# A change to a kernel

A Trainium2 kernel in raw Bass. Each change is traced through the code before it is run; then its result is given, and at the end why.

## The inputs

From the reference program:

~~~python
D_MODEL = 1024
BATCH = 1
SEQ = 1024
DEPTH = 2
DEC_BATCH = 8
DEC_SEQ = 4
PAST_LEN = 8192
PAGE_SIZE = 128
N_MIXERS = 2
BRANCH = D_MODEL
HEAD_DIM = 128
N_HEADS = BRANCH // HEAD_DIM
HEAD_DK = HEAD_DIM
HEAD_DV = HEAD_DIM
CONV_W = 3
HGRN_CHUNK = 64
N_CONV_LAYERS = (DEPTH + 1) // 2
N_HGRN_LAYERS = DEPTH // 2
RMS_EPS = 1e-6
LOG_F_FLOOR = -20.0
kernel_name = "hybrid_shortconv_hgrn2_decode_step"
_drawn_inputs = setup_inputs
def setup_inputs(seed: int = 0) -> dict:
    key = jax.random.key(seed)
    ks = jax.random.split(key, 11)
    E = BRANCH
    return {
        "x_prompt": jax.random.normal(ks[0], (BATCH, SEQ, D_MODEL), jnp.float32),
        "x_sample": jax.random.normal(ks[1], (DEC_BATCH, DEC_SEQ, D_MODEL), jnp.float32),
        "state_conv": jax.random.normal(ks[2], (N_CONV_LAYERS, DEC_BATCH, CONV_W - 1, E), jnp.float32),
        "state_hgrn": 0.5 * jax.random.normal(ks[3], (N_HGRN_LAYERS, DEC_BATCH, N_HEADS, HEAD_DK, HEAD_DV), jnp.float32),
        "norm_pre": 1.0 + 0.05 * jax.random.normal(ks[4], (DEPTH, D_MODEL), jnp.float32),
        "w_in": jax.random.normal(ks[5], (DEPTH, D_MODEL, 4 * E), jnp.float32) * D_MODEL ** -0.5,
        "conv_w": jax.random.normal(ks[6], (N_CONV_LAYERS, CONV_W, E), jnp.float32) * CONV_W ** -0.5,
        "hgrn_lb_logits": 0.5 * jax.random.normal(ks[7], (N_HGRN_LAYERS, E), jnp.float32),
        "hgrn_onorm": 1.0 + 0.05 * jax.random.normal(ks[8], (N_HGRN_LAYERS, HEAD_DV), jnp.float32),
        "w_out": jax.random.normal(ks[9], (DEPTH, E, D_MODEL), jnp.float32) * E ** -0.5,
        "norm_post": 1.0 + 0.05 * jax.random.normal(ks[10], (DEPTH, D_MODEL), jnp.float32),
    }
def setup_inputs(seed=0):
    import zlib
    import numpy as np
    out = dict(_drawn_inputs(seed))
    spreads = {}
    factors = {}
    for name, (base, spread) in spreads.items():
        noise = np.random.default_rng([zlib.crc32(name.encode()), seed]).standard_normal(out[name].shape)
        drawn = base * np.exp(spread * noise) if base else spread * noise
        out[name] = __import__('jax').numpy.asarray(drawn.astype(out[name].dtype))
    for name, factor in factors.items():
        out[name] = (out[name] * factor).astype(out[name].dtype)
    return out
~~~

## The kernel

This version passes the check below. Parts that the changes do not touch are left out, as marked.

~~~python
from contextlib import ExitStack
import concourse.bass as bass
from concourse import mybir
F32 = mybir.dt.float32
F32R = mybir.dt.float32r
U8 = mybir.dt.uint8
ALU = mybir.AluOpType
ACT = mybir.ActivationFunctionType
AX = mybir.AxisListType
P = 128
D = 1024
KT = D // P
NP = 1024
NB, NS = 8, 4
NSAMP = NB * NS
T = NP + NSAMP
CH = T // 3
NCH = 3
CK = NP // P
EPS = 1e-6
F_FLOOR = 2.061153622438558e-09
QSCALE = float(P) ** -0.5
B4 = 4
LEVELS = (4, 8, 16, 32, 64)
TT = CK + 1
HALF = D // 2
ORDER2 = (4, 0, 5, 1, 6, 2, 8, 3, 7)
PARTS = 4
class Events:
    def __init__(self, sem, names):
        self.sem, self.names = sem, list(names)
        self.index = {n: k for k, n in enumerate(self.names)}
        self.cursor = 0
    def now(self, name):
        assert self.names[self.cursor % len(self.names)] == name, (name, self.names[self.cursor % len(self.names)])
        self.cursor += 1
        return self.sem
    def at(self, round_, name):
        return round_ * len(self.names) + self.index[name] + 1
def build(nc, x_prompt, x_sample, state_conv, state_hgrn, norm_pre, w_in, conv_w, lb_logits, onorm,
          w_out, norm_post, y_prompt, y_sample, conv_p, conv_s, hgrn_p, hgrn_s):
    ctx = ExitStack()
    with ctx:
        def sb(name, shape, dt=F32):
            return ctx.enter_context(nc.sbuf_tensor(name, shape, dt))
        def sem(name):
            return ctx.enter_context(nc.semaphore(name))
        REG = 2 * KT * T
# ... lines 49 to 52 left out
        def halves(reg):
            return [reg[:, i * KT * T:(i + 1) * KT * T].rearrange("p (k t) -> p k t", k=KT) for i in range(2)]
        def wout_tile(reg, m):
            if m < 2:
                return [wsplit[:, m, i].rearrange("p k c -> p (k c)") for i in range(2)]
            at = 2 * (m - 2) * D
            return [reg[:, at + i * D:at + (i + 1) * D] for i in range(2)]
        ident = sb("ident", [P, P])
        cst = sb("cst", [P, 65])
        PRE, POST, CW, LBL, ONRM = 0, 2 * KT, 4 * KT, 7 * KT, 8 * KT
        lb = sb("lb", [P, 2, KT])
        eps = sb("eps", [P, 1])
# ... lines 65 to 68 left out
        ARENA = 11744
        arena = sb("arena", [P, ARENA])
        class Plan:
            def __init__(self, at=0):
                self.at = at
            def take(self, n):
                self.at += n
                assert self.at <= ARENA, self.at
                return arena[:, self.at - n:self.at]
        pl = Plan()
        st_x = [pl.take(D) for _ in range(3)]
# ... lines 80 to 84 left out
        st_lb = pl.take(4 * KT).rearrange("p (a k) -> p a k", a=4)
# ... lines 86 to 91 left out
        UL = 2 + NP
# ... lines 93 to 112 left out
        def rows_at(at):
            return arena[:, at:at + D]
# ... lines 115 to 120 left out
        def o_part(i, half):
            rows = (wraw[:, 0].rearrange("p k c -> p (k c)"), wraw[:, 1].rearrange("p k c -> p (k c)"), r_q, r_vr)[i]
            return rows[:, half * HALF:(half + 1) * HALF]
        bank = [ctx.enter_context(nc.psum_tensor(f"bank{i}", [P, 512], F32)) for i in range(8)]
        x1_dram = nc.dram_tensor("x1_scratch", (T, D), F32, kind="Internal").ap()
        x_in = [sem(f"x_in{i}") for i in range(3)]
        vec_in, cst_in = sem("vec_in"), sem("cst_in")
        w_in_s = [sem(f"w_loaded{i}") for i in range(2)]
        w_hi, w_lo = sem("w_hi"), sem("w_lo")
        proj_done = sem("proj_done")
        bank_free = [sem(f"bank_free{i}") for i in range(3)]
        pool_ev = Events(sem("pool_ev"), ["id0", "id"] + [f"m{m}{s}" for m in LEVELS if m < 64 for s in "abc"]
                         + ["b0", "b1", "b2", "d0", "d1", "d2", "qb0"])
        S_AN = Events(sem("start_act_norm"), ["sq", "sd"])
        S_AT = Events(sem("start_act_split"), ["hi"])
        S_DN = Events(sem("start_dve_norm"), ["rs", "xn"])
        S_DT = Events(sem("start_dve_split"), ["ta", "tb"])
        S_LO = Events(sem("start_dve_lo"), ["lo"])
        S_PE = Events(sem("start_pe"), ["ta", "tb"])
        K_PE, K_DVE, K_ACT = sem("const_pe"), sem("const_dve"), sem("const_act")
        C_ACT = Events(sem("conv_act"), ["g0", "g1", "g2", "h0", "h1", "h2"])
        C_DVE = Events(sem("conv_dve"), ["st", "cw", "a0", "a1", "a2", "last", "o0", "o1", "o2", "l0", "l1", "l2"])
        tail_pe, tail_act = sem("state_pe"), sem("state_act")
        y_done, w_used, part_done, part_moved = sem("y_done"), sem("w_out_used"), sem("part_done"), sem("part_moved")
        A_PO = Events(sem("out_act"), ["s0", "s1", "sd1", "sq", "sd2"])
        V_PO = Events(sem("out_dve"), ["ms", "rs", "t0", "t1", "x1", "rs2", "xn"])
        P_TR = Events(sem("turn_pe"), ["ta", "tb"])
        V_TR = Events(sem("turn_dve"), ["ga", "gb", "lo"])
        A_TR = Events(sem("turn_act"), ["hi"])
        A_P2 = Events(sem("out2_act"), ["s0", "s1", "sd1"])
        V_P2 = Events(sem("out2_dve"), ["ms", "rs", "t0", "t1", "x"])
        V_Y = Events(sem("out2_sum"), ["y0", "y1"])
        q_sig, z_sig = sem("q_sig"), sem("z_sig")
        PR = Events(sem("rec_pe"), ["vt", "dg", "L4", "kst", "L8", "os", "L16", "us", "L32", "L64",
                                    "kt", "u", "o0", "o1"])
        VR = Events(sem("rec_dve"), ["lb", "qc", "k", "fa", "f", "tt", "rf", "rt", "q0", "q2", "q3", "k0", "k2", "k3",
# ... lines 157 to 159 left out
        AR = Events(sem("rec_act"), ["vt", "kts", "os", "sqs", "kt", "sq0", "sq1", "sd", "sds"])
# ... lines 161 to 169 left out
        def wsrc(w, col):
            return w[:, bass.ds(col, P)].rearrange("(k p) c -> p k c", p=P)
        def emptied(n):
            return n + 1
        def bank_use(n):
            return n - KT
        MID = 6.5
        SPLIT_OUT = {3: (1, 2), 4: (3,), 5: (4,), 6: (5,), 7: (6,), 8: (7,)}
        def rows_of(i):
            return P if i < CK else NSAMP
        FIRST = ((0, 0), (0, 1), (1, 0), (1, 1), (0, 2), (1, 2), (2, 0), (2, 1), (2, 2))
        block = ctx.enter_context(nc.Block())
        @block.sync
        def _(sp):
            def load_w(n, src, slot, half, guard=True):
                if guard:
                    sp.wait_ge(w_lo, n - 1)
                sp.dma_start(wraw[:, slot], src).then_inc(w_in_s[slot], 16)
            for src, row, n in ((norm_pre, PRE, 2), (norm_post, POST, 2), (conv_w[0], CW, 3), (lb_logits, LBL, 1)):
                sp.dma_start(st_vec[row:row + n * KT, :], src.rearrange("l (k p) -> (l k) p", p=P)).then_inc(vec_in, 16)
            sp.dma_start(st_vec[ONRM:ONRM + 1, :], onorm).then_inc(vec_in, 16)
            sp.dma_start(st_row[0:2 * NB, :], state_conv[0].rearrange("b w c -> (b w) c")).then_inc(cst_in, 16)
            for i in range(9):
                r = P if i < 8 else NSAMP
                if i >= 3:
                    sp.wait_ge(S_DN.sem, S_DN.at(i - 3, "xn"))
                src = x_prompt[0, i * P:(i + 1) * P, :] if i < 8 else x_sample.rearrange("b s d -> (b s) d")
                sp.dma_start(st_x[i % 3][0:r, :], src).then_inc(x_in[i % 3], 16)
                if i == 2:
                    load_w(0, wsrc(w_in[0], 0), 0, 0, False)
                    load_w(1, wsrc(w_in[0], 2 * D), 1, 0, False)
            COL0 = (0, 2 * D, D, 3 * D)
            for t in (2, 3):
                load_w(t, wsrc(w_in[0], COL0[t]), t % 2, 1)
            with sp.Fori(1, KT) as j:
                for t in range(4):
                    load_w(j * 4 + t, wsrc(w_in[0], j * P + COL0[t]), t % 2, None)
            def wrows(w, k):
                return w[k * P:(k + 1) * P, :].rearrange("p (k c) -> p k c", k=KT)
            def x_rows(i, out):
                p, s = (y_prompt, y_sample) if out else (x_prompt, x_sample)
                return p[0, i * P:(i + 1) * P, :] if i < CK else s.rearrange("b s d -> (b s) d")
            def load_x(i):
                if i >= 3:
                    sp.wait_ge(V_PO.sem, V_PO.at(i - 3, "xn"))
                    sp.wait_ge(stored[i % 3], 16 * (i // 3))
                sp.dma_start(o_x[i % 3][0:rows_of(i), :], x_rows(i, False)).then_inc(xr_in[i % 3], 16)
            for k in range(KT):
                load_w(NW1 + k, wrows(w_out[0], k), k % 2, None)
# ... lines 219 to 226 left out
            QC, FC, VC, ZC = 0, D, 2 * D, 3 * D
            for i in range(TT):
                if i == 0:
                    for first in range(3):
# ... lines 231 to 233 left out
                sp.wait_ge(V_PO.sem, V_PO.at(i, "x1"))
                sp.dma_start(x1_dram[i * P:i * P + rows_of(i), :], o_x[i % 3][0:rows_of(i), :]).then_inc(stored[i % 3], 16)
                if i + 3 < TT:
                    load_x(i + 3)
            load_w(NW2 + 2, wsrc(w_in[1], FC), 0, None)
# ... lines 239 to 249 left out
            def load_x1(n):
                i = ORDER2[n]
                if n >= 3:
                    sp.wait_ge(stored[n % 3], 48 + 16 * (n // 3))
                sp.dma_start(o_x[n % 3][0:rows_of(i), :], x1_dram[i * P:i * P + rows_of(i), :]).then_inc(xr_in[n % 3], 16)
            load_x1(0)
            sp.dma_start(o_g, norm_post[1:2, :].broadcast_to([P, D])).then_inc(g_in, 16)
            load_x1(1)
            load_x1(2)
            for n in range(TT):
                i = ORDER2[n]
                sp.wait_ge(V_P2.sem, V_P2.at(n, "x"))
                sp.dma_start(x_rows(i, True), o_x[n % 3][0:rows_of(i), :]).then_inc(stored[n % 3], 16)
                if n + 3 < TT:
                    load_x1(n + 3)
# ... lines 265 to 300 left out
            def spread_v(h):
                pool.wait_ge(VR.sem, VR.at(h, "vs"))
                pool.tensor_tensor(r_kt[0:NSAMP, 0:NB * P].rearrange("p (b v) -> p b v", b=NB),
                                   r_vt[0:NSAMP, CK * P:].unsqueeze(1).broadcast_to([NSAMP, NB, P]),
                                   bmask[0:NSAMP, :].unsqueeze(2).broadcast_to([NSAMP, NB, P]),
                                   ALU.mult).then_inc(pool_rec, 1)
# ... lines 307 to 310 left out
        def _(pe):
# ... lines 312 to 320 left out
            mm.then_inc(K_PE, 1)
            pe.wait_ge(K_DVE, 2)
            pairs = ((3, 4), (5, 6))
            def turn_input(i):
                r = rows_of(i)
                pe.wait_ge(S_DN.sem, S_DN.at(i, "xn"))
                if i >= 2:
                    pe.wait_ge(S_DT.sem, S_DT.at(i - 2, "tb"))
                for half in range(2):
                    for k in range(4):
                        kk = half * 4 + k
                        mm = nc.tensor.transpose(bank[pairs[i % 2][half]][:, k * P:k * P + r],
                                                 st_n[i % 2][0:r, kk * P:(kk + 1) * P], ident[0:r, 0:r])
                    mm.then_inc(S_PE.now("ta" if half == 0 else "tb"), 1)
            def group(b, w, src, c, use, mid=None):
                pe.wait_ge(bank_free[b], emptied(use))
                for k in range(KT):
                    if mid and k == KT // 2:
                        mid()
                    rhs = [s[:, k, c * CH:(c + 1) * CH] for s in src]
                    for i, (wi, hi) in enumerate(((0, 0), (1, 0), (0, 1))):
                        mm = nc.tensor.matmul(bank[b][:, 0:CH], w[wi][:, k, :], rhs[hi],
                                              start=(k == 0 and i == 0), stop=(k == KT - 1 and i == 2))
                mm.then_inc(proj_done, 1)
            def slot(i):
                return [wsplit[:, i, 0], wsplit[:, i, 1]]
            h0, o0 = halves(reg_a), halves(reg_b)
            START = {4: (0, 0), 5: (1, 0), 7: (0, 1), 8: (1, 1)}
# ... lines 349 to 358 left out
            def conv_tiles(j, tiles):
                for t in tiles:
                    pe.wait_ge(w_lo, j * 4 + t + 1)
                    for c in range(NCH):
                        group(c, slot(t % 2), h0, c, j * 4 + t)
# ... lines 364 to 373 left out
            def products(k, halves_, w, src, i, start, stop):
                r = rows_of(i)
                for side, terms in ((0, (0, 1)), (1, (0,))):
                    for b, half in halves_:
                        for wi in terms:
                            mm = nc.tensor.matmul(bank[b][0:r, :], src[side][:, k, i * P:i * P + r],
                                                  w[wi][:, half * HALF:(half + 1) * HALF],
                                                  start=(start and side == 0 and wi == 0), stop=(stop and side == 1))
                return mm
            def turn_rows(i):
                r = rows_of(i)
                pe.wait_ge(V_PO.sem, V_PO.at(i, "xn"))
                if i:
                    pe.wait_ge(V_TR.sem, V_TR.at(i - 1, "gb"))
                for half, name in enumerate(("ta", "tb")):
                    for k in range(4):
                        kk = half * 4 + k
                        mm = nc.tensor.transpose(bank[6 + half][:, k * P:k * P + r],
                                                 o_n[i % 2][0:r, kk * P:(kk + 1) * P], ident[0:r, 0:r])
                    mm.then_inc(P_TR.now(name), 1)
# ... lines 394 to 404 left out
            TURN = {(3, 3): 0, (4, 3): 1, (4, 7): 2, (5, 7): 3, (6, 3): 4, (6, 7): 5, (7, 7): 6, (8, 7): 7}
# ... lines 406 to 417 left out
            def tokens(c, n=P):
                return slice(c * P, c * P + n)
            def level(h, m):
                b = bank[3 + LEVELS.index(m) % 2]
                if m == 64:
                    for c in range(CK):
                        mm = nc.tensor.matmul(b[0:64, c * 64:(c + 1) * 64], r_K[:, tokens(c, 64)],
                                              r_Q[:, c * P + 64:(c + 1) * P], start=True, stop=True)
                else:
                    for c in range(CK):
                        rhs = r_Q[:, tokens(c)].rearrange("p (b two r) -> p b two r", two=2, r=m)[:, :, 1, :]
                        mm = nc.tensor.matmul(b[:, c * 64:(c + 1) * 64].rearrange("p (b r) -> p b r", r=m),
                                              r_K[:, tokens(c)], rhs, start=True, stop=True)
                mm.then_inc(PR.now(f"L{m}"), 1)
            def turn_output(h):
                pe.wait_ge(VR.sem, VR.at(h, "ons"))
                for c in range(CK):
                    nc.tensor.transpose(bank[5 + c // 4][:, tokens(c % 4)], r_kt[:, tokens(c)], ident[:, :])
                nc.tensor.transpose(bank[7][:, 256:256 + NSAMP], r_kt[0:NSAMP, CK * P:],
                                    ident[0:NSAMP, 0:NSAMP]).then_inc(ot_done, 1)
# ... lines 438 to 506 left out
            def tile(n, s, use):
                pe.wait_ge(w_lo, n + 1)
                for c in range(NCH):
                    yield lambda c=c, mid=None: group(c, slot(s), h1, c, use, mid)
# ... lines 511 to 518 left out
            def iteration(j, last):
                base = NW2 - 1 + 4 * j
                for t in range(4):
                    runs = list(tile(base + t, (1 + t) % 2, bank_use(base + t)))
                    for c in range(NCH):
                        runs[c](mid=(lambda: rec(j - 1, MID, last)) if 3 * t + c == 7 else None)
                        rec(j - 1, 3 * t + c, last)
# ... lines 526 to 528 left out
            def part(n, ks):
                if ks[0] == 0:
                    if n >= NCH:
                        pe.wait_ge(part_moved, n - 2)
                    else:
                        pe.wait_ge(bank_free[n], emptied(bank_use(NW3)))
                for k in ks:
                    mm = products(k, ((n % 3, n % 2),), wout_tile(reg_b, k), o1, n // 2, k == 0, k == KT - 2)
                if ks[-1] == KT - 2:
                    mm.then_inc(part_done, 1)
            def first_parts(*ks):
                for k in ks:
                    pe.wait_ge(w_lo, NW3 + k + 1)
                    if k == 0:
                        pe.wait_ge(o_lo, KT - 1)
                    for n in range(NCH):
                        part(n, (k,))
            others = tuple(range(KT - 1))
            FILL = {4: (0, 1), 5: (2,), 6: (3,), 7: (4,), 8: (5, 6)}
# ... lines 548 to 567 left out
                    pe.wait_ge(o_rdy, KT)
                if i >= PARTS:
                    for k in range(KT - 1):
                        products(k, where, wout_tile(reg_b, k), o1, i, k == 0, False)
                if n == 0:
                    pe.wait_ge(o_lo, KT)
                    pe.wait_ge(w_lo, NW3 + KT)
                products(KT - 1, where, wout_tile(reg_b, KT - 1), o1, i, i < PARTS, True).then_inc(y_done, 1)
        @block.scalar
        def _(act):
            A = nc.scalar.activation
            def split_hi(s, half, used, dst=None):
                act.wait_ge(w_in_s[s], half * 16)
                act.wait_ge(proj_done, used)
                A(wsplit[:, s, 0] if dst is None else dst, wraw[:, s], ACT.Copy).then_inc(w_hi, 1)
            act.wait_ge(K_DVE, 3)
            A(st_lb[:, 1], st_lb[:, 0], ACT.Exp).then_inc(K_ACT, 1)
            def normalise(i):
                r = P if i < 8 else NSAMP
                act.wait_ge(x_in[i % 3], 16 * (i // 3 + 1))
                if i:
                    act.wait_ge(S_AN.sem, S_AN.at(i - 1, "sq"))
                A(st_scr[0:r, :], st_x[i % 3][0:r, :], ACT.Square,
                  accum_out=small[0:r, i:i + 1]).then_inc(S_AN.now("sq"), 1)
                act.wait_ge(S_AN.sem, S_AN.at(i, "sq"))
                A(small[0:r, 16 + i:17 + i], small[0:r, i:i + 1], ACT.Sqrt, bias=eps[0:r, :],
                  scale=1.0 / D).then_inc(S_AN.now("sd"), 1)
            def move_v(c):
                act.wait_ge(proj_done, 2 * c + 1)
                A(c_v[:, c * CH:(c + 1) * CH], bank[c][:, 0:CH], ACT.Copy).then_inc(bank_free[c], 1)
            normalise(0)
            for i in range(9):
                r = P if i < 8 else NSAMP
                if i < 8:
                    normalise(i + 1)
                if i in (5, 8):
                    move_v((0, 1)[i == 8])
                act.wait_ge(S_DT.sem, S_DT.at(i, "tb"))
                A(halves(reg_a)[0][:, :, i * P:i * P + r], st_t[i % 2].rearrange("p (k t) -> p k t", k=KT)[:, :, 0:r],
                  ACT.Copy).then_inc(S_AT.now("hi"), 1)
                if i in (2, 3):
                    split_hi(i - 2, 1, 0)
            move_v(2)
            act.wait_ge(S_LO.sem, S_LO.at(8, "lo"))
            def conv_tiles(j, first=False):
                for t in range(1 if first else 0, 4):
                    n3 = 12 * j + 3 * t
                    split_hi((t + 1) % 2, j * 2 + ((t + 1) // 2 + 1), n3 + 1)
                    if t == 0:
                        for c in range(NCH):
                            act.wait_ge(proj_done, n3 + (c + 1))
                            A(c_v[:, c * CH:(c + 1) * CH], bank[c][:, 0:CH], ACT.Copy).then_inc(bank_free[c], 1)
                    if t == 3:
                        for c in range(NCH):
                            act.wait_ge(proj_done, n3 + (c + 1))
                            A(c_g[:, c * CH:(c + 1) * CH], bank[c][:, 0:CH], ACT.Sigmoid).then_inc(C_ACT.now(f"g{c}"), 1)
                        for c in range(NCH):
                            act.wait_ge(C_DVE.sem, C_DVE.at(j, f"o{c}"))
                            A(reg_b[:, bass.ds(j * T + c * CH, CH)], c_o[:, c * CH:(c + 1) * CH],
                              ACT.Copy).then_inc(C_ACT.now(f"h{c}"), 1)
# ... lines 628 to 633 left out
            def square(src, dst, ev, name, col, r):
                A(dst[0:r, :], src, ACT.Square, accum_out=small[0:r, col:col + 1]).then_inc(ev.now(name), 1)
            def col(n, what):
                return 8 * (n % 2) + ("a", "b", "ms", "sd", "rs", "ms2", "sd2", "rs2").index(what)
            def root(n, src, dst, r, scale=1.0 / D):
                return A(small[0:r, col(n, dst):col(n, dst) + 1], small[0:r, col(n, src):col(n, src) + 1], ACT.Sqrt,
                         bias=eps[0:r, :], scale=scale)
            def squares_y(i):
                r = rows_of(i)
                if i >= 2:
                    act.wait_ge(P_TR.sem, P_TR.at(i - 2, "tb"))
                act.wait_ge(y_done, i + 1)
                for half in range(2):
                    square(bank[2 * (i % 3) + half][0:r, :], o_n[i % 2][:, half * HALF:(half + 1) * HALF], A_PO,
                           f"s{half}", col(i, "ab"[half]), r)
            def turned_hi(i):
                r = rows_of(i)
                act.wait_ge(V_TR.sem, V_TR.at(i, "gb"))
                A(halves(reg_b)[0][:, :, i * P:i * P + r], o_tr[i % 2].rearrange("p (k t) -> p k t", k=KT)[:, :, 0:r],
                  ACT.Copy).then_inc(A_TR.now("hi"), 1)
# ... lines 654 to 658 left out
            squares_y(0)
            for i in range(TT):
                r = rows_of(i)
                act.wait_ge(V_PO.sem, V_PO.at(i, "ms"))
                root(i, "ms", "sd", r).then_inc(A_PO.now("sd1"), 1)
# ... lines 664 to 676 left out
            def turn_hi(h):
                act.wait_ge(o_rdy, h + 1)
                A(reg_a[:, bass.ds(h * T, T)], r_o, ACT.Copy).then_inc(o_hi, 1)
            states = r_s.rearrange("p (b v) -> p b v", b=NB)
            def rec(h, s, last):
                if s == 1:
                    if last is None:
                        act.wait_ge(V_TR.sem, V_TR.at(TT - 1, "lo"))
                    else:
                        act.wait_ge(sp_out, h * 16)
# ... lines 687 to 710 left out
                elif s == 10:
# ... lines 712 to 714 left out
                    act.wait_ge(VR.sem, VR.at(h, "r1"))
                    A(small[:, 16:16 + CK], small[:, 0:CK], ACT.Sqrt, bias=eps[:, :], scale=1.0 / P).then_inc(AR.now("sd"), 1)
                    A(small[0:NSAMP, 16 + CK:17 + CK], small[0:NSAMP, CK:CK + 1], ACT.Sqrt, bias=eps[0:NSAMP, :],
                      scale=1.0 / P).then_inc(AR.now("sds"), 1)
# ... lines 719 to 736 left out
            for n, (i, c) in enumerate(FIRST):
                if n == 6:
                    for k in range(3):
                        act.wait_ge(stored[k], 48)
                    act.wait_ge(V_TR.sem, V_TR.at(TT - 1, "lo"))
                evac("qvf"[i], c, G_IN2 + n + 1, None)
                if n == 4:
# ... lines 744 to 746 left out
            def iteration(j, last):
                for t, kind in enumerate("qzvf"):
                    for c in range(NCH):
                        if c == 0:
                            split_hi(t % 2, 2 * j + (NW2 + t) // 2 + 1, G_IN2 - 3 + 3 * t + 12 * j)
                        evac(kind, c, G_IN2 - 3 + 3 * t + c + 1 + 12 * j, j - 1)
                        rec(j - 1, 3 * t + c, last)
# ... lines 754 to 756 left out
            def move_parts(first, last):
                for n in range(first, last):
                    act.wait_ge(part_done, n + 1)
                    A(o_part(n // 2, n % 2), bank[n % 3][:, :], ACT.Copy).then_inc(part_moved, 1)
            def split_out(k):
                split_hi(k % 2, (NW3 + k) // 2 + 1, G_OUT2, wout_tile(reg_b, k)[0].rearrange("p (k c) -> p k c", k=KT))
# ... lines 763 to 777 left out
            def squares_2(n):
                i = ORDER2[n]
                r = rows_of(i)
                if n >= 2:
                    act.wait_ge(V_P2.sem, V_P2.at(n - 2, "ms"))
                    act.wait_ge(A_P2.sem, A_P2.at(n - 2, "s1"))
                act.wait_ge(y_done, TT + n + 1)
                for half in range(2):
                    if i < PARTS:
                        act.wait_ge(V_Y.sem, V_Y.at(i, f"y{half}"))
                    src = o_part(i, half) if i < PARTS else bank[2 * (n % 4) + half]
                    square(src[0:r, :], o_n[n % 2][:, half * HALF:(half + 1) * HALF], A_P2,
                           f"s{half}", col(n, "ab"[half]), r)
            for n in range(TT):
                r = rows_of(ORDER2[n])
                squares_2(n)
                act.wait_ge(V_P2.sem, V_P2.at(n, "ms"))
                root(n, "ms", "sd", r).then_inc(A_P2.now("sd1"), 1)
        @block.vector
        def _(dve):
            V = nc.vector
            def split_lo(count, s, dst=None, hi=None):
                dve.wait_ge(w_hi, count)
                d, h = (wsplit[:, s, 1], wsplit[:, s, 0]) if dst is None else (dst, hi)
                V.tensor_tensor(d, wraw[:, s], h.bitcast(F32), ALU.subtract).then_inc(w_lo, 1)
            V.memset(eps[:, :], EPS)
            dve.wait_ge(K_PE, 1)
            V.tensor_copy(cst[:, :], bank[7][:, 0:65]).then_inc(K_DVE, 1)
            dve.wait_ge(K_PE, 2)
            V.tensor_copy(c_st, bank[6][:, 0:KT * 16]).then_inc(K_DVE, 1)
            dve.wait_ge(K_DVE, 2)
            V.tensor_tensor(st_lb[:, 0], cst[:, LBL:LBL + KT], cst[:, LBL:LBL + KT], ALU.subtract).then_inc(K_DVE, 1)
            dve.wait_ge(K_ACT, 1)
            V.reciprocal(st_lb[:, 2], st_lb[:, 1]).then_inc(K_DVE, 1)
            dve.wait_ge(K_DVE, 4)
            V.tensor_tensor(st_lb[:, 3], st_lb[:, 1], st_lb[:, 2], ALU.mult).then_inc(K_DVE, 1)
            dve.wait_ge(K_DVE, 5)
            V.tensor_tensor(lb[:, 0], st_lb[:, 3], st_lb[:, 3], ALU.subtract).then_inc(K_DVE, 1)
            dve.wait_ge(K_DVE, 6)
            V.tensor_scalar(lb[:, 1], lb[:, 0], -1.0, 1.0, ALU.mult, ALU.add).then_inc(K_DVE, 1)
            def normalise(i):
                r = P if i < 8 else NSAMP
                dve.wait_ge(S_AN.sem, S_AN.at(i, "sd"))
                V.reciprocal(small[0:r, 32 + i:33 + i], small[0:r, 16 + i:17 + i]).then_inc(S_DN.now("rs"), 1)
                dve.wait_ge(S_DN.sem, S_DN.at(i, "rs"))
                if i >= 2:
                    dve.wait_ge(S_PE.sem, S_PE.at(i - 2, "tb"))
                V.tensor_scalar(st_n[i % 2][0:r, :], st_x[i % 3][0:r, :], small[0:r, 32 + i:33 + i], None,
                                ALU.mult).then_inc(S_DN.now("xn"), 1)
            h_hi, h_lo = halves(reg_a)
            def start_lo(i):
                r = P if i < 8 else NSAMP
                dve.wait_ge(S_AT.sem, S_AT.at(i, "hi"))
                V.tensor_tensor(h_lo[:, :, i * P:i * P + r], st_t[i % 2].rearrange("p (k t) -> p k t", k=KT)[:, :, 0:r],
                                h_hi[:, :, i * P:i * P + r].bitcast(F32), ALU.subtract).then_inc(S_LO.now("lo"), 1)
            normalise(0)
            for i in range(9):
                r = P if i < 8 else NSAMP
                if i < 8:
                    normalise(i + 1)
                dst = st_t[i % 2].rearrange("p (k t) -> p k t", k=KT)
                if i >= 2:
                    dve.wait_ge(S_LO.sem, S_LO.at(i - 2, "lo"))
                for half, name in enumerate(("ta", "tb")):
                    dve.wait_ge(S_PE.sem, S_PE.at(i, name))
                    src = bank[((3, 4), (5, 6))[i % 2][half]][:, :].rearrange("p (k t) -> p k t", k=4)[:, :, 0:r]
                    g = cst[:, PRE + 4 * half:PRE + 4 * half + 4].unsqueeze(2).broadcast_to([P, 4, r])
                    V.tensor_tensor(dst[:, 4 * half:4 * half + 4, 0:r], src, g, ALU.mult).then_inc(S_DT.now(name), 1)
                if i:
                    start_lo(i - 1)
                if i in (3, 4):
                    split_lo(i - 2, i - 3)
            start_lo(8)
            dve.wait_ge(pool_ev.sem, pool_ev.at(0, "qb0"))
            for i, m in enumerate(LEVELS[:-1]):
                V.tensor_copy(masks[m][:, :], st_ms[:, 64 * i:64 * i + 64])
            V.memset(c_u[:, 0:2], 0.0)
            us = c_u[:, UL:].rearrange("p (b s) -> p b s", b=NB)
            accs = c_acc[:, NP:].rearrange("p (b s) -> p b s", b=NB)
            def conv_tiles(j, first=False):
                for t in range(4):
                    n3 = 12 * j + 3 * t
                    if t or not first:
                        split_lo(4 * j + (t + 2), (t + 1) % 2)
                    if t == 0:
                        V.tensor_copy(us[:, :, 0:2], c_st[:, bass.ds(j * 2 * NB, 2 * NB)]
                                      .rearrange("p (b w) -> p b w", b=NB)).then_inc(C_DVE.now("st"), 1)
                        for w in range(3):
                            ins = V.tensor_copy(c_w[:, w:w + 1], cst[:, bass.ds(j + CW + w * KT, 1)])
                        ins.then_inc(C_DVE.now("cw"), 1)
                    if t == 1:
                        for c in range(NCH):
                            dve.wait_ge(proj_done, 2 * c + 2 if first else n3 + (c + 1))
                            dve.wait_ge(bank_free[c], emptied(4 * j + 1))
                            a, b = c * CH, min((c + 1) * CH, NP)
                            ins = V.tensor_tensor(c_u[:, 2 + a:2 + b], bank[c][:, 0:b - a], c_v[:, a:b], ALU.mult)
                            if c == NCH - 1:
                                ins = V.tensor_tensor(us[:, :, 2:], bank[c][:, b - a:CH].rearrange("p (b s) -> p b s", b=NB),
                                                      c_v[:, b:].rearrange("p (b s) -> p b s", b=NB), ALU.mult)
                            ins.then_inc(bank_free[c], 1)
                        dve.wait_ge(C_DVE.sem, C_DVE.at(j, "cw"))
                        for c in range(NCH):
                            dve.wait_ge(bank_free[c], emptied(4 * j + 2))
                        V.tensor_scalar(c_acc[:, 0:NP], c_u[:, 0:NP], c_w[:, 0:1], None, ALU.mult)
                        V.tensor_scalar(accs, us[:, :, 0:NS], c_w[:, 0:1], None, ALU.mult).then_inc(C_DVE.now("a0"), 1)
                        for w in (1, 2):
                            dve.wait_ge(C_DVE.sem, C_DVE.at(j, f"a{w - 1}"))
                            V.scalar_tensor_tensor(c_acc[:, 0:NP], c_u[:, w:w + NP], c_w[:, w:w + 1], c_acc[:, 0:NP],
                                                   ALU.mult, ALU.add)
                            V.scalar_tensor_tensor(accs, us[:, :, w:w + NS], c_w[:, w:w + 1], accs, ALU.mult,
                                                   ALU.add).then_inc(C_DVE.now(f"a{w}"), 1)
                        V.tensor_copy(c_last[:, bass.ds(j * 18, 2)], c_u[:, NP:NP + 2])
                        V.tensor_copy(c_last[:, bass.ds(j * 18 + 2, 16)].rearrange("p (b w) -> p b w", b=NB),
                                      us[:, :, NS:]).then_inc(C_DVE.now("last"), 1)
                    if t == 2:
                        dve.wait_ge(C_DVE.sem, C_DVE.at(j, "a2"))
                        for c in range(NCH):
                            dve.wait_ge(proj_done, n3 + (c + 1))
                            cols = slice(c * CH, (c + 1) * CH)
                            V.tensor_tensor(c_acc[:, cols], bank[c][:, 0:CH], c_acc[:, cols], ALU.mult).then_inc(bank_free[c], 1)
                    if t == 3:
                        for c in range(NCH):
                            dve.wait_ge(C_ACT.sem, C_ACT.at(j, f"g{c}"))
                            cols = slice(c * CH, (c + 1) * CH)
                            V.tensor_tensor(c_g[:, cols], bank[c][:, 0:CH], c_g[:, cols], ALU.mult).then_inc(bank_free[c], 1)
                            dve.wait_ge(bank_free[c], emptied(4 * j + 4))
                            V.tensor_tensor(c_o[:, cols], c_acc[:, cols], c_g[:, cols], ALU.mult).then_inc(C_DVE.now(f"o{c}"), 1)
                        for c in range(NCH):
                            dve.wait_ge(C_ACT.sem, C_ACT.at(j, f"h{c}"))
                            V.tensor_tensor(reg_b[:, bass.ds(KT * T + c * CH + j * T, CH)], c_o[:, c * CH:(c + 1) * CH],
                                            reg_b[:, bass.ds(j * T + c * CH, CH)].bitcast(F32),
                                            ALU.subtract).then_inc(C_DVE.now(f"l{c}"), 1)
            conv_tiles(0, True)
            with dve.Fori(1, KT) as j:
                conv_tiles(j)
            def col(n, what, r):
                at = 8 * (n % 2) + ("a", "b", "ms", "sd", "rs", "ms2", "sd2", "rs2").index(what)
                return small[0:r, at:at + 1]
            def scaled_y(n, r, V_ev, A_ev, sources, x_ready):
                dve.wait_ge(A_ev.sem, A_ev.at(n, "s1"))
                V.tensor_tensor(col(n, "ms", r), col(n, "a", r), col(n, "b", r), ALU.add).then_inc(V_ev.now("ms"), 1)
                dve.wait_ge(A_ev.sem, A_ev.at(n, "sd1"))
                V.reciprocal(col(n, "rs", r), col(n, "sd", r)).then_inc(V_ev.now("rs"), 1)
                dve.wait_ge(V_ev.sem, V_ev.at(n, "rs"))
                for half in range(2):
# ... lines 923 to 928 left out
            def turned(i):
                r = rows_of(i)
                dst = o_tr[i % 2].rearrange("p (k t) -> p k t", k=KT)
                if i >= 2:
                    dve.wait_ge(A_TR.sem, A_TR.at(i - 2, "hi"))
                    dve.wait_ge(V_TR.sem, V_TR.at(i - 2, "lo"))
                for half, (name, g_name) in enumerate((("ta", "ga"), ("tb", "gb"))):
                    dve.wait_ge(P_TR.sem, P_TR.at(i, name))
                    src = bank[6 + half][:, :].rearrange("p (k t) -> p k t", k=4)[:, :, 0:r]
                    first = PRE + KT + 4 * half
                    g = cst[:, first:first + 4].unsqueeze(2).broadcast_to([P, 4, r])
                    V.tensor_tensor(dst[:, 4 * half:4 * half + 4, 0:r], src, g, ALU.mult).then_inc(V_TR.now(g_name), 1)
            def turned_lo(i):
                r = rows_of(i)
                hh, hl = halves(reg_b)
                dve.wait_ge(A_TR.sem, A_TR.at(i, "hi"))
                V.tensor_tensor(hl[:, :, i * P:i * P + r], o_tr[i % 2].rearrange("p (k t) -> p k t", k=KT)[:, :, 0:r],
                                hh[:, :, i * P:i * P + r].bitcast(F32), ALU.subtract).then_inc(V_TR.now("lo"), 1)
            for k in range(1, KT):
                hi, lo = [w.rearrange("p (k c) -> p k c", k=KT) for w in wout_tile(reg_a, k)]
                split_lo(NW1 + k + 1, k % 2, lo, hi)
            dve.wait_ge(g_in, 16)
            for i in range(TT):
# ... lines 952 to 958 left out
                dve.wait_ge(A_PO.sem, A_PO.at(i, "sd2"))
                V.reciprocal(col(i, "rs2", r), col(i, "sd2", r)).then_inc(V_PO.now("rs2"), 1)
                dve.wait_ge(V_PO.sem, V_PO.at(i, "rs2"))
                V.tensor_scalar(o_n[i % 2][0:r, :], o_x[i % 3][0:r, :], col(i, "rs2", r), None,
# ... lines 963 to 970 left out
            def pairs(ap, m):
                v = ap.rearrange("p (b two r) -> p b two r", two=2, r=m)
                return v[:, :, 0, :], v[:, :, 1, :]
# ... lines 974 to 996 left out
            def every(ap, n, i):
                return ap.rearrange("p (b n) -> p b n", n=n)[:, :, i]
            def prepare(h):
                V.tensor_copy(lbh[:, :].unsqueeze(2), lb[:, :, bass.ds(h, 1)]).then_inc(VR.now("lb"), 1)
                for c in range(NCH):
                    dve.wait_ge(bank_free[c], emptied(bank_use(NW2) + 3 + 4 * h))
                V.tensor_copy(r_Q, r_q).then_inc(VR.now("qc"), 1)
                dve.wait_ge(VR.sem, VR.at(h, "lb"))
                V.tensor_scalar(r_K, r_kr, lbh[:, 1:2], None, ALU.mult).then_inc(VR.now("k"), 1)
                V.tensor_scalar(r_f, r_f, lbh[:, 1:2], lbh[:, 0:1], ALU.mult, ALU.add).then_inc(VR.now("fa"), 1)
                dve.wait_ge(VR.sem, VR.at(h, "fa"))
                V.tensor_scalar(r_f, r_f, F_FLOOR, None, ALU.max).then_inc(VR.now("f"), 1)
                dve.wait_ge(VR.sem, VR.at(h, "f"))
                V.tensor_tensor(r_tt[:, :], every(r_f, 2, 0), every(r_f, 2, 1), ALU.mult).then_inc(VR.now("tt"), 1)
            def gate(h):
                dve.wait_ge(ot_done, h + 1)
                for a, b, src in ((0, 512, bank[5][:, :]), (512, NP, bank[6][:, :]), (NP, T, bank[7][:, 256:256 + NSAMP])):
                    ins = V.scalar_tensor_tensor(r_o[:, a:b], src, cst[:, ONRM:ONRM + 1], r_g[:, a:b], ALU.mult, ALU.mult)
                ins.then_inc(o_rdy, 1)
            def turn_lo(h):
                dve.wait_ge(o_hi, h + 1)
                V.tensor_tensor(reg_a[:, bass.ds(h * T + KT * T, T)], r_o, reg_a[:, bass.ds(h * T, T)].bitcast(F32),
                                ALU.subtract).then_inc(o_lo, 1)
            def rec(h, s, last):
                inv_f = r_am[:, 0:T // 2].rearrange("p (b two) -> p b two", two=2)
                inv_t = r_am[:, T // 2:3 * T // 4]
                if s == 0:
                    if last is not None:
                        gate(last)
                    dve.wait_ge(VR.sem, VR.at(h, "tt"))
                    V.reciprocal(inv_f, r_f.rearrange("p (b n) -> p b n", n=B4)[:, :, 1:3]).then_inc(VR.now("rf"), 1)
                    V.reciprocal(inv_t, every(r_tt[:, :], 2, 1)).then_inc(VR.now("rt"), 1)
                elif s == 1:
                    dve.wait_ge(VR.sem, VR.at(h, "rt"))
# ... lines 1031 to 1061 left out
                elif s == 7:
# ... lines 1063 to 1069 left out
                    for half, name in enumerate(("sn0", "snew")):
                        V.tensor_tensor(r_s[:, half * 512:(half + 1) * 512], r_s[:, half * 512:(half + 1) * 512],
                                        bank[5 + half][:, :], ALU.add).then_inc(VR.now(name), 1)
                    level(h, 64)
                elif s == 9:
# ... lines 1075 to 1086 left out
                elif s == 10:
                    for half in range(2):
                        dve.wait_ge(AR.sem, AR.at(h, f"sq{half}"))
                        V.tensor_reduce(small[:, 4 * half:4 * half + 4], r_sq[:, half * 512:(half + 1) * 512]
                                        .rearrange("p (c v) -> p c v", c=4), AX.X, ALU.add).then_inc(VR.now(f"r{half}"), 1)
                    dve.wait_ge(AR.sem, AR.at(h, "sd"))
                    V.reciprocal(small[:, 32:32 + CK], small[:, 16:16 + CK]).then_inc(VR.now("rs"), 1)
                    dve.wait_ge(AR.sem, AR.at(h, "sds"))
                    V.reciprocal(small[0:NSAMP, 32 + CK:33 + CK], small[0:NSAMP, 16 + CK:17 + CK]).then_inc(VR.now("rss"), 1)
                    dve.wait_ge(VR.sem, VR.at(h, "rss"))
                    for half in range(2):
# ... lines 1098 to 1103 left out
            def evac(kind, c, j):
                sig, buf = (q_sig, r_q) if kind == "q" else (z_sig, r_g)
                cols = slice(c * CH, (c + 1) * CH)
                dve.wait_ge(sig, 3 * j + (c + 1))
                V.scalar_tensor_tensor(buf[:, cols], buf[:, cols], QSCALE if kind == "q" else 1.0, bank[c][:, 0:CH],
                                       ALU.mult, ALU.mult).then_inc(bank_free[c], 1)
# ... lines 1110 to 1115 left out
            def iteration(j, last):
                prepare(j - 1)
                for t, kind in enumerate("qzvf"):
                    for c in range(NCH):
                        if kind == "q":
                            evac("q", c, j)
                        elif kind == "z":
                            evac("z", c, j - 1)
                        rec(j - 1, 3 * t + c, last)
                        if c == 0:
                            split_lo(4 * j + (NW2 + t + 1), t % 2)
# ... lines 1127 to 1141 left out
            for n, i in enumerate(ORDER2):
# ... lines 1143 to 1146 left out
                if i < PARTS:
                    dve.wait_ge(y_done, TT + n + 1)
                    dve.wait_ge(part_moved, 2 * i + 2)
                    for half in range(2):
                        V.tensor_tensor(o_part(i, half), o_part(i, half), sources[half][:, :],
                                        ALU.add).then_inc(V_Y.now(f"y{half}"), 1)
                    sources = [o_part(i, half) for half in range(2)]
                scaled_y(n, r, V_P2, A_P2, sources, 48 + 16 * (n // 3 + 1)).then_inc(V_P2.now("x"), 1)
_INS = ["x_prompt", "x_sample", "state_conv", "state_hgrn", "norm_pre", "w_in", "conv_w", "hgrn_lb_logits",
        "hgrn_onorm", "w_out", "norm_post"]
_OUTS = [(1, NP, D), (NB, NS, D), (1, 1, 2, D), (1, NB, 2, D), (1, 1, KT, P, P), (1, NB, KT, P, P)]
def kernel(**inputs):
# ... lines 1159 to 1163 left out
    for name in _INS:
        a = _np.ascontiguousarray(inputs[name])
        arrays[f"in_{name}"] = a
        args.append(nc.dram_tensor(f"in_{name}", a.shape, F32, kind="ExternalInput").ap())
    for i, shape in enumerate(_OUTS):
        args.append(nc.dram_tensor(f"out_{i}", shape, F32, kind="ExternalOutput").ap())
# ... lines 1170 to 1173 left out
~~~

## The check

Each version is built for the chip and then run in the instruction-level simulator with its race detector on. The run must end, and the outputs must be finite and agree with the reference within bounds. A version can fail by a data race, a semaphore race, a deadlock, NaN or inf, wrong values, a read of memory that it has not written, or a refusal by the build. The simulator fills memory that was never written with NaN and refuses most reads of bytes that still belong to an earlier tile. The race detector takes semaphore waits and drains, with what follows from them, as order. Queue order serves between TensorE's matmuls and transposes, except in the row-tile case below; on another engine it does not order a compute instruction's write after an earlier compute instruction's read, whatever the distance. It also counts as data races, when nothing orders them, two engines on one PSUM bank and 32-partition quadrant, reads included; two matmuls from different row tiles of one tiling mode into one bank and quadrant; and two Pool instructions in which different Q7 cores both read or both write the same 16 partitions, the cores being counted from each operand's start partition. A wait on an engine's compute instruction covers its earlier compute instructions. Most reads of SBUF or PSUM bytes last written under another tensor's name are refused, padding included.

## Change 1, to the kernel above

~~~diff
--- before.py
+++ after.py
@@ -185,16 +185,20 @@
                 if guard:
                     sp.wait_ge(w_lo, n - 1)
                 sp.dma_start(wraw[:, slot], src).then_inc(w_in_s[slot], 16)
+            def load_input(i):
+                r = rows_of(i)
+                src = x_prompt[0, i * P:(i + 1) * P, :] if i < 8 else x_sample.rearrange("b s d -> (b s) d")
+                sp.dma_start(st_x[i % 3][0:r, :], src).then_inc(x_in[i % 3], 16)
+            load_input(0)
             for src, row, n in ((norm_pre, PRE, 2), (norm_post, POST, 2), (conv_w[0], CW, 3), (lb_logits, LBL, 1)):
                 sp.dma_start(st_vec[row:row + n * KT, :], src.rearrange("l (k p) -> (l k) p", p=P)).then_inc(vec_in, 16)
             sp.dma_start(st_vec[ONRM:ONRM + 1, :], onorm).then_inc(vec_in, 16)
             sp.dma_start(st_row[0:2 * NB, :], state_conv[0].rearrange("b w c -> (b w) c")).then_inc(cst_in, 16)
             for i in range(9):
-                r = P if i < 8 else NSAMP
                 if i >= 3:
                     sp.wait_ge(S_DN.sem, S_DN.at(i - 3, "xn"))
-                src = x_prompt[0, i * P:(i + 1) * P, :] if i < 8 else x_sample.rearrange("b s d -> (b s) d")
-                sp.dma_start(st_x[i % 3][0:r, :], src).then_inc(x_in[i % 3], 16)
+                if i:
+                    load_input(i)
                 if i == 2:
                     load_w(0, wsrc(w_in[0], 0), 0, 0, False)
                     load_w(1, wsrc(w_in[0], 2 * D), 1, 0, False)
@@ -580,8 +584,6 @@
                 act.wait_ge(w_in_s[s], half * 16)
                 act.wait_ge(proj_done, used)
                 A(wsplit[:, s, 0] if dst is None else dst, wraw[:, s], ACT.Copy).then_inc(w_hi, 1)
-            act.wait_ge(K_DVE, 3)
-            A(st_lb[:, 1], st_lb[:, 0], ACT.Exp).then_inc(K_ACT, 1)
             def normalise(i):
                 r = P if i < 8 else NSAMP
                 act.wait_ge(x_in[i % 3], 16 * (i // 3 + 1))
@@ -596,10 +598,11 @@
                 act.wait_ge(proj_done, 2 * c + 1)
                 A(c_v[:, c * CH:(c + 1) * CH], bank[c][:, 0:CH], ACT.Copy).then_inc(bank_free[c], 1)
             normalise(0)
+            normalise(1)
             for i in range(9):
                 r = P if i < 8 else NSAMP
-                if i < 8:
-                    normalise(i + 1)
+                if i + 2 < TT:
+                    normalise(i + 2)
                 if i in (5, 8):
                     move_v((0, 1)[i == 8])
                 act.wait_ge(S_DT.sem, S_DT.at(i, "tb"))
@@ -608,6 +611,8 @@
                 if i in (2, 3):
                     split_hi(i - 2, 1, 0)
             move_v(2)
+            act.wait_ge(K_DVE, 3)
+            A(st_lb[:, 1], st_lb[:, 0], ACT.Exp).then_inc(K_ACT, 1)
             act.wait_ge(S_LO.sem, S_LO.at(8, "lo"))
             def conv_tiles(j, first=False):
                 for t in range(1 if first else 0, 4):
@@ -807,14 +812,6 @@
             V.tensor_copy(c_st, bank[6][:, 0:KT * 16]).then_inc(K_DVE, 1)
             dve.wait_ge(K_DVE, 2)
             V.tensor_tensor(st_lb[:, 0], cst[:, LBL:LBL + KT], cst[:, LBL:LBL + KT], ALU.subtract).then_inc(K_DVE, 1)
-            dve.wait_ge(K_ACT, 1)
-            V.reciprocal(st_lb[:, 2], st_lb[:, 1]).then_inc(K_DVE, 1)
-            dve.wait_ge(K_DVE, 4)
-            V.tensor_tensor(st_lb[:, 3], st_lb[:, 1], st_lb[:, 2], ALU.mult).then_inc(K_DVE, 1)
-            dve.wait_ge(K_DVE, 5)
-            V.tensor_tensor(lb[:, 0], st_lb[:, 3], st_lb[:, 3], ALU.subtract).then_inc(K_DVE, 1)
-            dve.wait_ge(K_DVE, 6)
-            V.tensor_scalar(lb[:, 1], lb[:, 0], -1.0, 1.0, ALU.mult, ALU.add).then_inc(K_DVE, 1)
             def normalise(i):
                 r = P if i < 8 else NSAMP
                 dve.wait_ge(S_AN.sem, S_AN.at(i, "sd"))
@@ -848,6 +845,14 @@
                 if i in (3, 4):
                     split_lo(i - 2, i - 3)
             start_lo(8)
+            dve.wait_ge(K_ACT, 1)
+            V.reciprocal(st_lb[:, 2], st_lb[:, 1]).then_inc(K_DVE, 1)
+            dve.wait_ge(K_DVE, 4)
+            V.tensor_tensor(st_lb[:, 3], st_lb[:, 1], st_lb[:, 2], ALU.mult).then_inc(K_DVE, 1)
+            dve.wait_ge(K_DVE, 5)
+            V.tensor_tensor(lb[:, 0], st_lb[:, 3], st_lb[:, 3], ALU.subtract).then_inc(K_DVE, 1)
+            dve.wait_ge(K_DVE, 6)
+            V.tensor_scalar(lb[:, 1], lb[:, 0], -1.0, 1.0, ALU.mult, ALU.add).then_inc(K_DVE, 1)
             dve.wait_ge(pool_ev.sem, pool_ev.at(0, "qb0"))
             for i, m in enumerate(LEVELS[:-1]):
                 V.tensor_copy(masks[m][:, :], st_ms[:, 64 * i:64 * i + 64])
~~~

### Trace

1. The hunks in order.
 - SP: `load_input(i)` is defined and `load_input(0)` is issued before the vector loads. The loop issues trips 1 to 8. It touches `st_x`, `x_in`.
 - ACT: the wait `K_DVE >= 3` and the Exp (`st_lb`, `K_ACT`) leave the head of the queue.
 - ACT: `normalise(1)` goes before the loop, and trip i runs `normalise(i + 2)`. It touches `small`, `st_scr`, `S_AN`, `eps`.
 - ACT: the wait and the Exp come back after `move_v(2)`.
 - DVE: the `lb` chain (`K_ACT >= 1`, `K_DVE` 4 to 6) leaves the head and comes back after `start_lo(8)`.

2. Input loads. Load 0 goes to slot 0 and raises `x_in[0]` to 16; loads 1 and 2 fill slots 1 and 2; load 3 waits for `S_DN.at(0, "xn")` = 2; load 8 waits for xn(5) = 12. `rows_of(8)` is 32 = NSAMP, the row count used before. Every slot has one load at a time, so `16 * (i // 3 + 1)` still has one meaning.

3. Does ACT running one tile further ahead block? Trip 0 runs normalise(2), whose load is unguarded. Trip 3 runs normalise(5): load 5 needs xn(2), which DVE issues at the head of its trip 1. Trip 6 runs normalise(8): load 8 needs xn(5), DVE trip 4. DVE trip 3 ends with `split_lo(1, 0)`, which needs ACT's `split_hi` of trip 2, already past. Trip 7 gives 9 < 9, false, so nine normalisations run in all, and `S_AN` goes sq, sd in turn. No cycle shows up here.

4. `st_x` reuse: load i waits for xn(i-3); DVE reached that after `S_AN.at(i-3, "sd")`, which covers ACT's Square on that slot. That order holds. `st_scr` is rewritten only after the preceding sq wait.

5. Does the moved Exp deadlock with the moved chain? DVE waits for `K_ACT >= 1` after `start_lo(8)`. ACT gets to Exp after `move_v(2)`, which needs `proj_done >= 5`. The fifth group needs splits of the input and weights, which DVE issues before its new wait (`split_lo` in trips 3 and 4, `start_lo(8)`). The start schedule of PE is partly left out, but no printed line makes it wait on `lb`. `K_DVE` stands at 3 before Exp, so the counts 4, 5, 6, 7 keep their order. `lb` is first read in `prepare`, much later, after many self-waits on DVE.

6. `st_lb` sits in the arena, and `c_v` is written by `move_v` before Exp now. The offsets of `c_v` are in left-out lines, so overlap cannot be decided.

7. What else did the removed `act.wait_ge(K_DVE, 3)` cover? DVE's first instruction is `V.memset(eps[:, :], EPS)`, with no `then_inc`. The next DVE increments are the `cst` copy (`K_DVE` 1), the `c_st` copy (2) and the subtraction (3). A wait for 3 on ACT therefore covered the memset too. Who reads `eps`? `normalise` on ACT does: `ACT.Sqrt, bias=eps[0:r, :]`.

8. The new ACT queue from its start: `wait x_in[0] >= 16`; Square(0), S_AN 1; wait `S_AN >= 1`; Sqrt(0) reading `eps`. `x_in[0]` comes from SP's `load_input(0)`, which is SP's first DMA and waits for nothing. `S_AN` is raised by ACT alone. So no edge leads from DVE's memset to Sqrt(0). Normalise(1) has the same gap: `x_in[1]` and `S_AN` only.

9. Could a later line close it? The first ACT wait on anything DVE produced is `S_DT.at(0, "tb")` in trip 0, after the Sqrts of tiles 0, 1 and 2. DVE cannot even produce S_DT before it gets sd(0). The printed head of the ACT block has no gap between its start and `normalise(0)`. The Trainium skill calls the engines independent processors that synchronise only through semaphores, so the memset being first in its queue orders nothing on ACT.

10. Weighing. The memset would very likely be done in time, before a load of 512 KiB lands, so the values would be right; yet the write of `eps` by DVE and its read by ACT have no ordering, on every schedule. A detector that accepts only waits and drains should report a data race on `eps`, at the first Sqrt. The other places closed or, for `c_v`, stay undecidable.

Verdict before the run: it fails with a data race (chance of passing: 4 in 100).

### Result

The version failed with a data race.

~~~text
RaceCondition: Single-core race (core 0)
READ(eps) without proper synchronization with prior op WRITE(eps) which is DVE instruction #1, but this READ is only synchronized with DVE instructions through #0.
Prior Instruction I-4193 : DVE Memset out=[dt.float32@eps_set:[[1, 128], [1, 1]]] mode=Const constant=897988541 
Current Instruction I-3473 : ACT Activation wait:S[start_act_norm]>=1 out=[dt.float32@small_set+16:[[48, 128], [1, 1]]] in=[dt.float32@small_set:[[48, 128], [1, 1]], dt.float32@eps_set:[[1, 128], [1, 1]], 0.0009765625, 0] func=ActivationFunctionType.Sqrt  update:S[start_act_norm]++1
~~~

## Trying a fix

Steps 7 to 9 found it. DVE instruction #1 is `V.memset(eps[:, :], EPS)`; the reader is ACT's first Sqrt, which waits only for `start_act_norm` >= 1, hence "through #0". The memset needs its own increment, awaited before `normalise(0)`; waiting on `K_DVE` would bring the constants back in front.

~~~diff
--- before.py
+++ after.py
@@ -139,4 +139,5 @@
         S_PE = Events(sem("start_pe"), ["ta", "tb"])
         K_PE, K_DVE, K_ACT = sem("const_pe"), sem("const_dve"), sem("const_act")
+        eps_done = sem("eps_done")
         C_ACT = Events(sem("conv_act"), ["g0", "g1", "g2", "h0", "h1", "h2"])
         C_DVE = Events(sem("conv_dve"), ["st", "cw", "a0", "a1", "a2", "last", "o0", "o1", "o2", "l0", "l1", "l2"])
@@ -598,4 +599,5 @@
                 act.wait_ge(proj_done, 2 * c + 1)
                 A(c_v[:, c * CH:(c + 1) * CH], bank[c][:, 0:CH], ACT.Copy).then_inc(bank_free[c], 1)
+            act.wait_ge(eps_done, 1)
             normalise(0)
             normalise(1)
@@ -806,5 +808,5 @@
                 d, h = (wsplit[:, s, 1], wsplit[:, s, 0]) if dst is None else (dst, hi)
                 V.tensor_tensor(d, wraw[:, s], h.bitcast(F32), ALU.subtract).then_inc(w_lo, 1)
-            V.memset(eps[:, :], EPS)
+            V.memset(eps[:, :], EPS).then_inc(eps_done, 1)
             dve.wait_ge(K_PE, 1)
             V.tensor_copy(cst[:, :], bank[7][:, 0:65]).then_inc(K_DVE, 1)
~~~

The wait orders the `eps` write before every Sqrt on ACT, and the memset waits for nothing, so no cycle arises. No count of `K_DVE` moves. The cost is one more semaphore. The remaining risk is a second fault behind the first: the late Exp and `lb` chain use `st_lb` after `move_v` has written `c_v`, and whether these overlap in the arena rests on left-out lines. Passing is still likely. Chance of passing: 82 in 100.

The patched version passed the check.

The run confirms that the added edge suffices with both moves kept; the patched version was not run on a chip. The patch cures the fault and gives up no part of the change: ACT waits only for a memset that waits for nothing. The doubt about `st_lb` and `c_v` rested on left-out lines.

## Why change 1 failed

The rule comes from the check: semaphore waits and drains, with what follows from them, count as order, and a wait on an engine's compute instruction covers its earlier compute instructions. Before the change, `act.wait_ge(K_DVE, 3)` ahead of `normalise(0)` protected the Sqrt that way, though the memset carried no increment.

The Trainium skill's architecture overview calls unsynchronised concurrent access to the same memory a real hazard, so the missing order is real on a chip. No run shows whether the memset would ever come late behind an input load.

The trace in hindsight. Step 7 decided it, by listing what the removed wait also covered; steps 8 and 9 hold as well.

One clause of step 5 is too broad: `lb[:, 0]` is first read by the chain's own last `V.tensor_scalar`, behind `K_DVE >= 6`, and `prepare` holds only the first printed read outside the chain. The recounts hold: xn(0) is 2, xn(5) is 12, and `K_DVE` runs 4 to 7 in the moved chain.

Step 6 rested on left-out arena offsets, and step 5 partly on the unprinted PE schedule. The patched version keeps both moves, so for the check its pass settles the doubts about `c_v` and a deadlock. The timing remark in step 10 is a guess that no run tests.

To carry over. When a change removes a wait or moves it later on an engine's queue, list every earlier instruction that the wait covered, including setup writes without an increment and what the producing engine had itself waited for. Then find which instructions now ahead of the wait's new place touch the same memory, where at least one side writes, or form another pair that the check counts as a race (such as two engines on one PSUM bank and 32-partition quadrant, reads included), and check that another wait or an explicit drain still orders each pair.
